# A change to a kernel

A Trainium2 kernel in Tile. Each change is traced through the code before it is run; then its result is given, and at the end why.

## The inputs

From the reference program:

~~~python
D_MODEL = 1024
BATCH = 1
SEQ = 1024
DEPTH = 1
DEC_BATCH = 8
DEC_SEQ = 8
PAST_LEN = 8192
PAGE_SIZE = 128
EPS = 1e-6
POOL_WINDOWS = (2, 4, 8, 16)
N_POOL_GROUPS = len(POOL_WINDOWS)
D_POOL = D_MODEL // 2
POOL_GROUP = D_POOL // N_POOL_GROUPS
POOL_BUF = max(POOL_WINDOWS) - 1
SSM_EXPAND = 2
D_INNER = SSM_EXPAND * D_MODEL
HEAD_DIM = 64
N_HEADS = D_INNER // HEAD_DIM
N_BC_GROUPS = 4
HEADS_PER_GROUP = N_HEADS // N_BC_GROUPS
D_STATE = 128
CONV_W = 4
D_XBC = D_INNER + 2 * N_BC_GROUPS * D_STATE
CHUNK = 128
N_BRANCH = 2
SPLITS = (D_POOL, 2 * D_POOL, 2 * D_POOL + D_INNER, 2 * D_POOL + D_INNER + D_XBC,
          2 * D_POOL + D_INNER + D_XBC + N_HEADS)
IN_COLS = 2 * D_POOL + D_INNER + D_XBC + N_HEADS + N_BRANCH * D_MODEL
kernel_name = "pool_ssd_gated_hybrid_step"
_drawn_inputs = setup_inputs
def setup_inputs(seed: int = 0) -> dict:
    key = jax.random.key(seed)
    ks = jax.random.split(key, 24)
    nrm = lambda k, shape, s: jax.random.normal(k, shape, jnp.float32) * s
    dt0 = jnp.exp(jax.random.uniform(ks[13], (DEPTH, N_HEADS), jnp.float32, np.log(1e-3), np.log(1e-1)))
    return {
        "x_prompt": nrm(ks[0], (BATCH, SEQ, D_MODEL), 1.0),
        "x_sample": nrm(ks[1], (DEC_BATCH, DEC_SEQ, D_MODEL), 1.0),
        "state_pool": nrm(ks[2], (DEPTH, DEC_BATCH, POOL_BUF, D_POOL), 1.0),
        "state_conv": nrm(ks[3], (DEPTH, DEC_BATCH, CONV_W - 1, D_XBC), 1.0),
        "state_ssm": nrm(ks[4], (DEPTH, DEC_BATCH, N_HEADS, HEAD_DIM, D_STATE), 0.5),
        "c_prompt": nrm(ks[5], (BATCH, D_MODEL), 1.0),
        "c_sample": nrm(ks[6], (DEC_BATCH, D_MODEL), 1.0),
        "w_ada": nrm(ks[7], (DEPTH, D_MODEL, 3 * D_MODEL), 0.5 * D_MODEL ** -0.5),
        "b_ada": nrm(ks[8], (DEPTH, 3 * D_MODEL), 0.02),
        "norm_g": 1.0 + nrm(ks[9], (DEPTH, D_MODEL), 0.05),
        "w_in": nrm(ks[10], (DEPTH, D_MODEL, IN_COLS), D_MODEL ** -0.5),
        "conv_w": nrm(ks[11], (DEPTH, CONV_W, D_XBC), CONV_W ** -0.5),
        "conv_b": nrm(ks[12], (DEPTH, D_XBC), 0.02),
        "dt_bias": dt0 + jnp.log(-jnp.expm1(-dt0)),
        "a_log": jnp.log(jax.random.uniform(ks[14], (DEPTH, N_HEADS), jnp.float32, 1.0, 16.0)),
        "d_skip": 1.0 + nrm(ks[15], (DEPTH, N_HEADS), 0.1),
        "ssm_norm_g": 1.0 + nrm(ks[16], (DEPTH, D_INNER), 0.05),
        "pool_w": nrm(ks[17], (DEPTH, N_POOL_GROUPS, POOL_GROUP, POOL_GROUP), POOL_GROUP ** -0.5),
        "pool_scale": 1.0 + nrm(ks[18], (DEPTH, D_POOL), 0.1),
        "w_pool_out": nrm(ks[19], (DEPTH, D_POOL, D_MODEL), D_POOL ** -0.5),
        "w_ssm_out": nrm(ks[20], (DEPTH, D_INNER, D_MODEL), D_INNER ** -0.5),
        "w_o": nrm(ks[21], (DEPTH, D_MODEL, D_MODEL), D_MODEL ** -0.5),
        "final_g": 1.0 + nrm(ks[22], (D_MODEL,), 0.05),
    }
def setup_inputs(seed=0):
    import zlib
    import numpy as np
    out = dict(_drawn_inputs(seed))
    spreads = {}
    factors = {'d_skip': 8.0, 'ssm_norm_g': 7.011, 'pool_scale': 5.987}
    for name, (base, spread) in spreads.items():
        noise = np.random.default_rng([zlib.crc32(name.encode()), seed]).standard_normal(out[name].shape)
        drawn = base * np.exp(spread * noise) if base else spread * noise
        out[name] = __import__('jax').numpy.asarray(drawn.astype(out[name].dtype))
    for name, factor in factors.items():
        out[name] = (out[name] * factor).astype(out[name].dtype)
    return out
~~~

## The kernel

This version passes the check below. Parts that the changes do not touch are left out, as marked.

~~~python
from contextlib import ExitStack
import concourse.bass as bass
import concourse.tile as tile
from concourse import mybir
from concourse.masks import make_identity
from concourse._compat import with_exitstack
F32 = mybir.dt.float32
F32R = mybir.dt.float32r
AF = mybir.ActivationFunctionType
ALU = mybir.AluOpType
PSUM = bass.MemoryType.PSUM
DRAM = bass.MemoryType.DRAM
PRI = 0
PRIO = 2000
PW = (1,)
RAW = 3
# ... lines 17 to 24 left out
P = 128
D = 1024
KT = D // P
SEQ = 1024
NB = 8
NS = 64
T = SEQ + NS
DI = 2048
NH = 32
# ... lines 34 to 36 left out
CH = 128
NC = SEQ // CH
EPS = 1e-6
C_UP, C_ZP, C_Z, C_X, C_DT, C_G = 0, 512, 1024, 3072, 6144, 6176
# ... lines 41 to 44 left out
HF, SB = T // 2, T // 4
# ... lines 46 to 53 left out
):
    nc = tc.nc
    uid = [0]
    def nm(s):
        uid[0] += 1
        return f"{s}_{uid[0]}"
    cp = ctx.enter_context(tc.tile_pool(name="cp", bufs=1))
    wp = ctx.enter_context(tc.tile_pool(name="wp", bufs=3))
    sm = ctx.enter_context(tc.tile_pool(name="sm", bufs=2))
# ... lines 63 to 66 left out
    def open_(name, bufs, side="left"):
        cm = tc.tile_pool(name=name, bufs=bufs, side=side, reuse_waits="tile")
# ... lines 69 to 71 left out
        for _ in range(n):
# ... lines 73 to 75 left out
    pa = open_("pa", 1)
    right = tc.tile_pool(name="tf", bufs=1, side="right", reuse_waits="tile")
# ... lines 78 to 82 left out
    def PB():
        return psB.tile([P, 512], F32, tag="ps", name=nm("ps"))
    def PA():
        return psA.tile([P, 512], F32, tag="mm", name=nm("mm"))
    def const(shape, name, dt=F32):
        return cp.tile(shape, dt, tag=name, name=name)
    load = nc.sync.dma_start
    store_ = nc.scalar.dma_start
    mm = nc.tensor.matmul
    act = nc.scalar.activation
    V = nc.vector
    ident = const([P, P], "ident")
# ... lines 95 to 97 left out
    nc.gpsimd.affine_select(blk, blk, [[-8, NB]], ALU.is_ge, 0.0, base=0, channel_multiplier=1)
    nc.gpsimd.affine_select(blk, blk, [[8, NB]], ALU.is_ge, 0.0, base=7, channel_multiplier=-1)
    ones = const([P, P], "ones")
    nc.gpsimd.memset(ones, 1.0)
    eps = const([P, 1], "eps")
    nc.gpsimd.memset(eps, EPS)
    rc = const([P, 15], "rc")
    for t in range(15):
        nc.gpsimd.memset(rc[:, t:t + 1], 1.0 / (t + 1))
# ... lines 107 to 113 stand in the diff
    store_(vb[40:44, :], pool_scale[0].rearrange("(m p) -> m p", p=P))
    act(c9, c9, AF.Silu)
    scT = const([P, KT, 32], "scT")
    nc.gpsimd.memset(scT, 0.0)
    ps = PB()
    for k in range(KT):
        nc.tensor.transpose(ps[:, k * 9:k * 9 + 9], c9[:, k * P:(k + 1) * P], ident[:9, :9])
    V.tensor_copy(scT[:, :, 0:9], ps[:, :72].rearrange("p (k b) -> p k b", b=9))
    vT = const([P, 44], "vT")
    ps = PB()
    nc.tensor.transpose(ps[:, :44], vb, ident[:44, :44])
    V.tensor_copy(vT, ps[:, :44])
    V.tensor_scalar(vT[:, 8:16], vT[:, 8:16], 1.0, None, ALU.add)
    pscl = vT[:, 40:44]
    def split(raw, ncols=P):
        hi = wp.tile([P, 4, P], F32R, tag="whi", name=nm("whi"), bufs=4)
        lo = wp.tile([P, 4, P], F32R, tag="wlo", name=nm("wlo"), bufs=4)
        act(hi[:, :, :ncols], raw[:, :, :ncols], AF.Copy)
        nc.gpsimd.tensor_tensor(lo[:, :, :ncols], raw[:, :, :ncols], hi[:, :, :ncols].bitcast(F32), ALU.subtract)
# ... lines 133 to 145 stand in the diff
    def wcols(c0):
        return lambda: prep(w_in[0, :, c0:c0 + P], KT)
    xr = []
    ss = const([P, 9], "ss")
    rs = const([P, 9], "rs")
    hh_ = [None] * KT
    hl_ = [None] * KT
    def x_load(i):
        n = P if i < 8 else NS
        xt = HS([P, D])
# ... lines 156 to 160 left out
            sqj = pa.tile([P, D], F32, tag="rawA", name=nm("sqj"), bufs=3)
# ... lines 162 to 180 left out
        for half in range(2):
# ... lines 182 to 185 left out
    def x0_turn(k, after=None):
# ... lines 187 to 199 left out
        for half in range(2):
# ... lines 201 to 211 left out
    for half in range(2):
        mr = pa.tile([P, 256], F32, tag="rawA", name=nm("mr"), bufs=3)
        act(mr, pm[half][:, :256], AF.Copy)
        ps = PB()
# ... lines 216 to 224 left out
    def h_group(g3):
# ... lines 226 to 231 left out
        for k in range(KT):
            t = tf[k][:, o:o + w]
            if g3 == 0:
                hh_[k] = H()
                src = t
            else:
                src = x_turn(g3, k)
            hi = hh_[k][:, o:o + w]
            sc, sh = md[:, 8 + k], md[:, k]
            direct = g3 == 0 and k < DIR
# ... lines 242 to 248 stand in the diff
                                sc[:, 1:9].unsqueeze(2).to_broadcast([P, NB, 8]), ALU.mult)
                V.tensor_tensor(ts_, ts_, sh[:, 1:9].unsqueeze(2).to_broadcast([P, NB, 8]), ALU.add)
            if not direct:
                ins = act(hi, t, AF.Copy)
            if g3 == 0:
                h_ins.append(ins)
# ... lines 255 to 263 left out
    def gemm(w, rh, rl, nk, done, blocks=GB):
        for _ in gemm_(w, rh, rl, nk, done, blocks):
            pass
    def gemm_(w, rh, rl, nk, done, blocks=GB):
        for o, n in blocks:
            ps = PA()
            for k in range(nk):
                hi, lo = w[k // 4]
                a, b = hi[:, k % 4, :], lo[:, k % 4, :]
                mm(ps[:, :n], a, rh[k][:, o:o + n], start=(k == 0), stop=False)
                mm(ps[:, :n], a, rl[k][:, o:o + n], start=False, stop=False)
                mm(ps[:, :n], b, rh[k][:, o:o + n], start=False, stop=(k == nk - 1))
            with tc.high_priority(PRI):
                done(o, n, ps)
            yield
    dtb = const([P, 2], "dtb")
# ... lines 280 to 293 stand in the diff
        nc.tensor.transpose(ps[:, 120:136], dx.rearrange("m h r -> m (h r)"), ident[:16, :16])
        V.tensor_copy(cvT, ps[:, :120])
        V.tensor_copy(Dv, ps[:, 120:136])
    def dram(name, shape):
        return dr.tile(list(shape), F32, tag=name, name=name)
    acs_d, E_d, dts_d = dram("acs_d", [NH, T]), dram("E_d", [NH, T]), dram("dts_d", [P, T])
    gs_d = [dram(f"gs{m}", [P, T]) for m in range(8)]
    gp_d = [dram(f"gp{m}", [P, T]) for m in range(8)]
    m1_d = [dram(f"m1{m}", [P, T]) for m in range(8)]
    yp_d = [dram(f"yp{m}", [P, T]) for m in range(4)]
# ... lines 304 to 312 left out
    def combine():
# ... lines 314 to 317 left out
        def part(lst, k, src, gps=False):
# ... lines 319 to 334 left out
    def pair_w(c0, c1, pri):
        def run():
            with tc.high_priority(pri):
                raws = []
                for j in range(2):
                    r = pa.tile([P, 4, 2, P], F32, tag="rawA", name=nm("rawA"), bufs=3)
                    rows_ = w_in[0, j * 512:(j + 1) * 512]
                    if c1 == c0 + P:
                        load(r, rows_[:, c0:c0 + 2 * P].rearrange("(k p) (t c) -> p k t c", p=P, c=P))
                    else:
                        for t, c in enumerate((c0, c1)):
                            load(r[:, :, t], rows_[:, c:c + P].rearrange("(k p) c -> p k c", p=P))
                    raws.append(r)
                b11, b12, b21, b22 = raws[0][:, :, 0], raws[0][:, :, 1], raws[1][:, :, 0], raws[1][:, :, 1]
                def diff(eng, x, y):
                    t = raw_()
                    eng.tensor_tensor(t, x, y, ALU.subtract)
                    return t
                w = [split(b11)]
                t1 = diff(V, b12, b11)
                t2 = diff(V, b22, t1)
                w.append(split(t2))
                w += [split(diff(nc.gpsimd, b22, b12)), split(t1), split(b21), split(diff(nc.gpsimd, t2, b21)), split(b22)]
            return w
        return run
# ... lines 360 to 372 left out
    def strassen(w, d0, d1):
        def tmp(tag):
            return pa.tile([P, 2, SB], F32, tag=tag, name=nm(tag))
        def add(x, y):
            return lambda s, p: V.tensor_tensor(y[:, s], x[:, s], p, ALU.add)
        def out(d, o, x, buf, op=ALU.add):
            def use(s, p):
                def put(dst, a=0, b=SB, v=lambda t: t):
                    V.tensor_tensor(dst, v(x[:, s, a:b]), v(p[:, a:b]), op)
                d(o + SB * s, SB, put, buf)
            return use
        def fourth(s, p):
            out(d1, HF, u3, c2)(s, p)
            add(u2, u2)(s, p)
        s1, u2, u3, c2 = tmp("s1"), tmp("u2"), tmp("u3"), tmp("c2")
        product(w[0], a_part(0, 0), lambda s, p: act(s1[:, s], p, AF.Copy))
        yield
        product(w[1], s_part(S2), add(s1, u2))
        yield
        product(w[2], s_part(S3), add(u2, u3))
        yield
        product(w[3], s_part(S1), fourth)
        yield
        product(w[4], a_part(0, 1), out(d0, 0, s1, s1))
        yield
        product(w[5], a_part(1, 1), out(d0, HF, u3, u3, ALU.subtract))
        yield
        product(w[6], lambda k, s: (hh_[k][:, HF + SB * s:HF + SB * s + SB], hl_[k][:, HF + SB * s:HF + SB * s + SB]),
                out(d1, 0, u2, u2))
# ... lines 402 to 414 stand in the diff
            act(buf[:, s], buf[:, s], func)
            if s:
# ... lines 417 to 425 stand in the diff
            ps = PA()
            for kk in range(2):
# ... lines 428 to 434 stand in the diff
            store_(dts_d[:, o:o + n], s[:, :n])
    gas = []
    def GA(shape):
        return gas[0].tile(list(shape), F32, tag="GA", name=nm("GA"), bufs=7)
    def small(shape, tag, bufs):
        return gas[0].tile(list(shape), F32, tag=tag, name=nm(tag), bufs=bufs)
# ... lines 441 to 450 stand in the diff
            if e < n:
                comb(us[:, :, 15:23], e, n, lambda t: t.rearrange("p (b t) -> p b t", t=8))
        yield done
        V.memset(up[:, 0:15], 0.0)
        ps = PB()
        nc.tensor.transpose(ps[:, :120], stp, ident[:120, :120])
# ... lines 457 to 464 stand in the diff
        o15, o64 = [sm.tile([n, P], F32, tag="o27", name=nm("o15")) for n in (15, NS)]
        act(o15, ps[:15, :P], AF.Copy)
        act(o64, ps[:NS, P:2 * P], AF.Copy)
        store_(new_pool_p[0, 0, :, gi * P:(gi + 1) * P], o15)
        store_(new_pool_s[0, :, 7:15, gi * P:(gi + 1) * P], o64)
        a = up
        av = us
        for l in range(L):
# ... lines 473 to 475 left out
            bv = small([P, NB, 23], "bv", 2)
            V.tensor_tensor(b[:, o0:], a[:, o0:15 + SEQ], a[:, o0 - st:15 + SEQ - st], ALU.add)
            V.tensor_tensor(bv[:, :, o0:], av[:, :, o0:], av[:, :, o0 - st:23 - st], ALU.add)
            a, av = b, bv
        wn = WINS[gi]
        d = GA([P, T])
        V.scalar_tensor_tensor(d[:, :SEQ], a[:, 15:], 1.0 / wn, up[:, 15:], ALU.mult, ALU.subtract)
        e = sm.tile([P, 15], F32, tag="edge", name=nm("edge"), bufs=1)
        V.tensor_tensor(e[:, :wn - 1], a[:, 15:15 + wn - 1], rc[:, :wn - 1], ALU.mult)
# ... lines 485 to 490 stand in the diff
            mm(ps[:, :n], pwt, d[:, o:o + n], start=True, stop=True)
# ... lines 492 to 502 stand in the diff
        tags = iter(("s1", "u2", "u3", "c2", "s1", "u2"))
        def sink(dst):
            def done(o, n, ps):
                buf = pa.tile([P, HF], F32, tag=next(tags), name=nm("g0"))
                act(buf[:, :n], ps[:, :n], AF.Sigmoid)
                store_(dst[:, o:o + n], buf[:, :n])
            return done
        dn = [sink(gs_d[0]), sink(gs_d[1])]
        for bi in range(3):
            if bi:
                h_group(bi)
            for t in range(2):
# ... lines 515 to 525 stand in the diff
        def done(o, n, comb, buf):
            e = min(o + n, SEQ) - o
            comb(rp[:, 3 + o:3 + o + e], 0, e)
            if e < n:
                comb(seg[:, :, 3:11], e, n, lambda t: t.rearrange("p (b t) -> p b t", t=8))
        yield done
        t27 = sm.tile([P, 27], F32, tag="t27", name=nm("t27"))
        nc.gpsimd.tensor_copy(t27.rearrange("p (s t) -> p s t", t=3),
                              rp[:, SEQ:SEQ + 99].rearrange("p (s t) -> p s t", t=11)[:, :, 0:3])
        ps = PB()
# ... lines 536 to 539 left out
        store_(new_conv_s[0, :, :, mc * P:(mc + 1) * P], o27[3:27])
        n = CW_ - 3
        d = GA([P, CW_])
        act(d[:, :n], rp[:, 0:n], AF.Identity, scale=cvT[:, mc:mc + 1], bias=cvT[:, 96 + mc:97 + mc])
        for k in range(1, 4):
            V.scalar_tensor_tensor(d[:, :n], rp[:, k:k + n], cvT[:, 24 * k + mc:24 * k + mc + 1], d[:, :n],
                                   ALU.mult, ALU.add)
        s64 = sm.tile([P, NB, 8], F32, tag="rsm", name=nm("s64"))
        act(d[:, :SEQ], d[:, :SEQ], AF.Silu)
# ... lines 549 to 554 stand in the diff
        nc.gpsimd.memset(maskS, 1.0)
        nc.gpsimd.affine_select(maskS, maskS, [[8, NB], [1, 8]], ALU.is_ge, 0.0, base=0, channel_multiplier=-1)
        nc.gpsimd.affine_select(maskS, maskS, [[-8, NB], [0, 8]], ALU.is_ge, 0.0, base=0, channel_multiplier=1)
        nc.gpsimd.tensor_copy(blkS.rearrange("p (b i) -> p b i", i=8), blk.unsqueeze(2).to_broadcast([NS, NB, 8]))
        for rr in range(3):
            nc.gpsimd.tensor_copy(blk3[32 * rr:32 * rr + 32], blk[:32, 0:4])
        F = 9 * NH
        s0 = sp.tile([P, 8 * P], F32, tag="dec", name="s0", bufs=2)
        s1 = sp.tile([P, NS], F32, tag="bt", name="s1", bufs=2)
        load(s0, dts_d[:, :SEQ])
# ... lines 565 to 570 stand in the diff
            if c0 == 8:
                V.memset(ps[NS:, :P], 0.0)
            cs = range(c0, min(c0 + 4, 9))
            for c in cs:
                n = P if c < 8 else NS
                nc.tensor.transpose(ps[:n, (c - c0) * P:(c - c0 + 1) * P], s0[:, c * P:c * P + n] if c < 8 else s1, ident)
            V.tensor_reduce(x[:, c0 * NH:(c0 + len(cs)) * NH].rearrange("p (c h) -> p c h", h=NH),
                            ps[:, :len(cs) * P].rearrange("p (c r h) -> p c h r", r=4, h=NH),
                            axis=mybir.AxisListType.X, op=ALU.add)
# ... lines 580 to 588 left out
        for kk in (15, 13, 11, 9, 7, 5, 3):
            V.scalar_tensor_tensor(p, p, 1.0 / kk, s2, ALU.add, ALU.mult)
        V.scalar_tensor_tensor(p, p, 1.0, e, ALU.add, ALU.mult)
        dt = dtT.rearrange("p c h -> p (c h)")
        V.scalar_tensor_tensor(dt, p, 2.0, r, ALU.mult, ALU.add)
        A = sp.tile([P, NH], F32, tag="A", name="A", bufs=1)
        load(A, a_log[0].partition_broadcast(P))
        with tc.issue_after(e_ins.ins):
            act(A, A, AF.Exp)
# ... lines 598 to 603 stand in the diff
        pt = PB()
        mm(pt[:, :256], ones, a[:, :256], start=True, stop=True)
        mm(pt[:NS, 256:F], blkS, a[:NS, 256:F], start=True, stop=True)
        ac = acT.rearrange("p c h -> p (c h)")
        wd = wdT.rearrange("p c h -> p (c h)")
        for n, f in ((P, slice(0, 256)), (NS, slice(256, F))):
            V.tensor_copy(ac[:n, f], pa_[:n, f])
            V.tensor_tensor(wd[:n, f], pt[:n, f], ac[:n, f], ALU.subtract)
            act(wd[:n, f], wd[:n, f], AF.Exp, scale=-1.0)
            V.tensor_tensor(wd[:n, f], wd[:n, f], dt[:n, f], ALU.mult)
        sel3 = sp.tile([NS, 2, 3, 32], F32, tag="hst", name="sel3", bufs=2)
# ... lines 615 to 625 stand in the diff
            ps = PB()
            for c in cs:
                m = P if c < 8 else NS
                nc.tensor.transpose(ps[:NH, (c - c0) * P:(c - c0) * P + m], acT[:m, c, :], ident[:m, :m])
            at = sp.tile([P, 512], F32, tag="xd", name=nm("at"), bufs=2)[:NH]
            V.tensor_copy(at[:, :n], ps[:NH, :n])
            store_(acs_d[:, c0 * P:c0 * P + n], at[:, :n])
# ... lines 633 to 639 stand in the diff
        if c < NC:
            nc.gpsimd.affine_select(dec, dec, [[0, 8], [1, P]], ALU.is_ge, FAR, base=0, channel_multiplier=-1)
        else:
# ... lines 643 to 648 stand in the diff
        S = P if c < NC else NS
        for hh in range(2):
            load(E2[64 * hh:64 * hh + 64],
                 E_d[8 * g:8 * g + 8, c * P:c * P + S].rearrange("(q h) t -> h q t", h=2)[hh].partition_broadcast(64))
    def inner(xd, dec, S):
        pi = PB()
        for h in range(8):
            q, hh = divmod(h, 2)
            mm(pi[64 * hh:64 * hh + 64, q * S:(q + 1) * S], xd[:S, h, :], dec[:S, h], start=True, stop=True)
        return pi[:, :4 * S].rearrange("p (q i) -> p q i", i=S)
    def spt(shape, tag, bufs, dt=F32):
        return sp.tile(list(shape), dt, tag=tag, name=nm(tag), bufs=bufs)
    def ssd_samples(g):
        S = NS
        xb = spt([P, 6, NS], "hst", 2)
        load(xb, xbc_d[g][:, :, SEQ:])
        Bf, Cf = xb[:, 4], xb[:, 5]
        E2 = spt([P, 4, NS], "hst", 2)
# ... lines 667 to 672 stand in the diff
            h0 = spt([P, 4, P], "h0", 3)
            load(h0, state_ssm[0, 4 * hf:4 * hf + 4, 8 * g + 2 * q:8 * g + 2 * q + 2].rearrange("b h p n -> (h p) b n"))
            h0s[j] = h0
        h0_load(0)
        yield
        px = PB()
        for q in range(4):
            nc.tensor.transpose(px[:S, q * P:(q + 1) * P], xb[:, q], ident)
        pc = PB()
        mm(pc[:S, :S], Bf, Cf, start=True, stop=True)
        xd = spt([P, 8, 64], "xd", 2)
        V.tensor_tensor(xd[:S], px[:S].rearrange("p (h d) -> p h d", d=64),
                        dtT[:S, NC, 8 * g:8 * g + 8].unsqueeze(2).to_broadcast([S, 8, 64]), ALU.mult)
        V.tensor_tensor(dec, dec, pc[:S, :S].unsqueeze(1).to_broadcast([S, 8, S]), ALU.mult)
        h0_load(1)
        yield
# ... lines 689 to 694 stand in the diff
                "p q (r i) -> p q r i", i=32)
            nc.gpsimd.tensor_copy(rep, xb[:, 0:5, 32 * hf:32 * hf + 32].unsqueeze(2).to_broadcast([P, 5, 3, 32]))
            px = PB()
            for q in range(4):
                nc.tensor.transpose(px[:96, q * P:(q + 1) * P], rep[:, q].rearrange("p r i -> p (r i)"), ident)
            pb = PB()
            nc.tensor.transpose(pb[:96, :P], rep[:, 4].rearrange("p r i -> p (r i)"), ident)
# ... lines 702 to 706 left out
            act(xh[:96], xsf[:96], AF.Copy)
            V.tensor_tensor(xh[64:96], xsf[64:96], xh[64:96].bitcast(F32), ALU.subtract)
            bx = spt([P, P], "bt", 2, F32R)
            act(bx[:96], pb[:96, :P], AF.Copy)
            V.tensor_tensor(bx[32:64], pb[32:64, :P], bx[32:64].bitcast(F32), ALU.subtract)
            Bb = spt([P, 4, P], "dec", 2, F32R)
            V.tensor_tensor(Bb[:96], bx[:96].bitcast(F32).unsqueeze(1).to_broadcast([96, 4, P]),
                            blk3.unsqueeze(2).to_broadcast([96, 4, P]), ALU.mult)
# ... lines 715 to 720 stand in the diff
                if q < 4:
                    j = 4 * hf + q
                    if j + 2 < 8:
                        h0_load(j + 2)
                    pt = PB()
                    for b in range(4):
                        nc.tensor.transpose(pt[:, b * P:(b + 1) * P], h0s[j][:, b, :], ident)
                    hts[q] = spt([P, 512], ("hT", "yt")[q % 2], 1)
                    act(hts[q], pt, AF.Copy)
                if q > 0:
# ... lines 731 to 737 left out
                    pu = PB()
                    mm(pu, xh[:96, r * P:(r + 1) * P], Bb[:96].rearrange("p b n -> p (b n)"), start=True, stop=True)
                    for b in range(4):
                        cc_ = 32 * hf + 8 * b + 7
                        V.scalar_tensor_tensor(h0[:, b, :], h0[:, b, :], E2[:, r, cc_:cc_ + 1],
                                               pu[:, b * P:(b + 1) * P], ALU.mult, ALU.add)
                    store_(new_ssm_s[0, 4 * hf:4 * hf + 4, 8 * g + 2 * r:8 * g + 2 * r + 2]
                           .rearrange("b h p n -> (h p) b n"), h0)
                if q < 4:
# ... lines 747 to 752 stand in the diff
            tn = spt([P, 4, P], "yt", 1)[:, :, :32]
            V.tensor_tensor(tn.rearrange("p q (b i) -> p q b i", i=8),
                            pn.rearrange("p (q b i) -> p q b i", q=4, i=32)[:, :, :, 0:8],
                            E2[:, :, 32 * hf:32 * hf + 32].rearrange("p q (b i) -> p q b i", i=8), ALU.mult)
            th = t[:, :, 32 * hf:32 * hf + 32]
            V.tensor_tensor(th, th, tn, ALU.add)
            yield
        store_(ys_d[g], t)
# ... lines 761 to 767 left out
    def upair(gi):
        return pair(C_UP + gi * P, C_ZP + gi * P, u_unit(gi), zp_unit(gi))
    def gpair(c0, func, d):
        return pair(c0, c0 + P, to_dram(func, d[0]), to_dram(func, d[1]), PRIO if c0 == C_Z else PRI)
    zpairs = [gpair(C_Z + m * P, AF.Silu, (z_d[m // 4][:, m % 4], z_d[m // 4][:, m % 4 + 1])) for m in range(0, 16, 2)]
    gpairs = [gpair(C_G + m * P, AF.Sigmoid, gp_d[m:m + 2]) for m in range(0, 8, 2)]
    gpairs += [gpair(C_G + D + m * P, AF.Sigmoid, gs_d[m:m + 2]) for m in range(2, 8, 2)]
    light = zpairs + gpairs
    heavy = [upair(3)]
    for g in range(NG):
# ... lines 778 to 784 stand in the diff
        nxt = 0
        done_w = 0
        for i, (pf, run) in enumerate(units):
            if pf is not None:
                while nxt < len(widx) and nxt <= done_w + ahead:
                    pend[widx[nxt]] = units[widx[nxt]][0]()
                    nxt += 1
                done_w += 1
                it = run(pend.pop(i))
                for _ in it or ():
                    if beside is not None:
# ... lines 796 to 801 stand in the diff
        out, j = [], 0
        for i, u in enumerate(main):
            out.append(u)
            e = (i + 1) * len(side) // len(main)
            out += side[j:e]
            j = e
        return out
    def to_conv():
        nonlocal right
        right.__exit__(None, None, None)
        right = tc.tile_pool(name="ga", bufs=1, side="right", reuse_waits="tile")
        gas.append(right.__enter__())
    def to_ssd():
        nonlocal right, sd, sp, mask, maskS, blkS, dtT, acT, wdT, wd3, blk3, Elb
        right.__exit__(None, None, None)
        sd_cm = tc.tile_pool(name="sd", bufs=1, side="right", reuse_waits="tile")
        sd = sd_cm.__enter__()
        right_all.append(sd_cm)
        def one(shape, name):
            return sd.tile(shape, F32, tag=name, name=name, bufs=1)
        mask, maskS, blkS = one([P, P], "mask"), one([NS, NB, 8], "maskS"), one([NS, NS], "blkS")
        dtT, acT, wdT = one([P, 9, NH], "dtT"), one([P, 9, NH], "acT"), one([P, 9, NH], "wdT")
# ... lines 824 to 831 stand in the diff
    x_norm(1)
    x_norm(2)
# ... lines 834 to 852 stand in the diff
    close(3)
    right.__exit__(None, None, None)
    gp = open_("gp", 8)
    gq = open_("gq", 2)
    cl = open_("cl", 2)
    right = tc.tile_pool(name="ck", bufs=2, side="right", reuse_waits="tile")
    ck = right.__enter__()
    def G(shape=(P, T), dt=F32):
        return gp.tile(list(shape), dt, tag="G", name=nm("G"))
    def R(shape=(P, T), dt=F32):
        return gq.tile(list(shape), dt, tag="R", name=nm("R"), bufs=2)
    ny = [1]
    def Y4(dt=F32R):
        ny[0] += 1
        return (gq if ny[0] // 2 % 2 else gp).tile([P, 4, T], dt, tag="Y", name=nm("Y"), bufs=2)
# ... lines 868 to 911 stand in the diff
            y = R()
            load(y, yp_d[gi])
            act(ph[:, gi], y, AF.Copy)
            V.tensor_tensor(pl[:, gi], y, ph[:, gi].bitcast(F32), ALU.subtract)
        ph_.extend(ph[:, gi] for gi in range(4))
        pl_.extend(pl[:, gi] for gi in range(4))
    ph_, pl_ = [], []
    def P_unit(m):
        def run(w):
            sg = R()
            load(sg, gp_d[m])
            def done(o, n, ps):
                V.tensor_tensor(sg[:, o:o + n], ps[:, :n], sg[:, o:o + n], ALU.mult)
            yield from gemm_(w, ph_, pl_, 4, done)
            store_(m1_d[m], sg)
# ... lines 927 to 929 left out
    def ckt(shape, tag, bufs=2):
# ... lines 931 to 944 left out
    def sample_end(g):
        sz = ckt([P, 4, P], "sz")[:, :, :NS]
        load(sz, z_d[g][:, :, SEQ:])
        v = ckt([P, 4, P], "v")[:, :, :NS]
        load(v, ys_d[g])
        finish(g, SEQ, NS, v, sz)
    def chunk(g, c):
        o = c * P
        xb = ckt([P, 6, P], "xb", 3)
        load(xb, xbc_d[g][:, :, o:o + P])
        Bf, Cf = xb[:, 4], xb[:, 5]
# ... lines 956 to 961 stand in the diff
        sz = ckt([P, 4, P], "sz")
        load(sz, z_d[g][:, :, o:o + P])
        px = PB()
        for q in range(4):
            nc.tensor.transpose(px[:, q * P:(q + 1) * P], xb[:, q], ident)
        pbc = PB()
        nc.tensor.transpose(pbc[:, :P], Bf, ident)
        mm(pbc[:, P:2 * P], Bf, Cf, start=True, stop=True)
# ... lines 970 to 1006 left out
        if c == NC - 1:
            pt = PB()
            for q in range(4):
                nc.tensor.transpose(pt[:, q * P:(q + 1) * P], hn[:, q * P:(q + 1) * P], ident)
            fo = ckt([P, 4, P], "fo", 1)
            act(fo, pt.rearrange("p (q n) -> p q n", n=P), AF.Copy)
            store_(new_ssm_p[0, 0, 8 * g:8 * g + 8].rearrange("(q h) p n -> (h p) q n", h=2), fo)
    def S_unit(g, m, done):
        def run(w):
# ... lines 1016 to 1022 stand in the diff
            def done(o, n, ps, a=acc[m]):
                act(a[:, o:o + n], ps[:, :n], AF.Copy)
        else:
            def done(o, n, ps, a=acc[m]):
                V.tensor_tensor(a[:, o:o + n], ps[:, :n], a[:, o:o + n], ALU.add)
        return done
# ... lines 1029 to 1036 stand in the diff
    left = iter(())
    def pieces():
        ws = {}
        nxt = 0
        for i, (pf, run) in enumerate(prods):
            while nxt < len(prods) and nxt <= i + 1:
                ws[nxt] = prods[nxt][0]()
# ... lines 1044 to 1062 stand in the diff
            next(seq[i + 1])
        products(i + 0.4)
        next(seq[i], None)
        if i % NC == 3:
# ... lines 1067 to 1072 stand in the diff
    right.__exit__(None, None, None)
    right_all.pop().__exit__(None, None, None)
    close(1)
    mp = ctx.enter_context(tc.tile_pool(name="mp", bufs=8, side="right", reuse_waits="tile"))
    mq = open_("mq", 5)
    def M(shape=(P, T), dt=F32):
        return mq.tile(list(shape), dt, tag="m", name=nm("m"))
    def M8(shape, dt=F32R):
        return mp.tile(list(shape), dt, tag="m8", name=nm("m8"))
    rstd = sq_acc
    for o, n in BLK:
        ps = PB()
# ... lines 1085 to 1092 left out
    def wo_prep(k, mem):
        if k < 4:
            hi, lo = w4[0][:, k, :D], w4[1][:, k, :D]
        else:
            hi, lo = mem((P, D), F32R), mem((P, D), F32R)
        for half in range(2):
            c = slice(half * 512, half * 512 + 512)
            raw = raw_([P, 512])
            load(raw, w_o[0, k * P:(k + 1) * P, c])
            act(hi[:, c], raw, AF.Copy)
# ... lines 1103 to 1109 stand in the diff
            for part in wo[k]:
                for half in range(2):
                    mm(pso[half], sh, part[:, half * 512:half * 512 + 512],
                       start=(k == 0 and part is wo[k][0]), stop=(k == 7 and part is wo[k][1]))
        samples.append(sample_mm)
        hi, lo = mem((P, SEQ), F32R), mem((P, SEQ), F32R)
        for o, n in (((0, 384), (384, 384), (768, 256)) if k == 7 else ((0, SEQ),)):
            act(hi[:, o:o + n], acc[k][:, o:o + n], AF.Copy)
# ... lines 1118 to 1136 left out
    def tail_unit(m):
        pf, run_ = S_unit(3, m, m_done)
        def run(w):
            for _ in run_(w):
                pass
            if m < 5:
                wo_prep(m, M)
            if m < 7:
                m_split(m, M8 if m < 4 else G)
            if m < 5:
                with tc.high_priority(PRIO):
                    samples[m]()
# ... lines 1149 to 1160 left out
    def w2k(tag):
        return wp.tile([P, 512], F32, tag=tag, name=nm("half"), bufs=4)
# ... lines 1163 to 1170 left out
    for half in range(2):
# ... lines 1172 to 1181 left out
        for half in range(2):
# ... lines 1183 to 1187 left out
        for half in range(2):
# ... lines 1189 to 1193 left out
        ps = PB()
# ... lines 1195 to 1198 left out
        for half in range(2):
# ... lines 1200 to 1213 left out
        for j, (c0, cw) in enumerate(cuts):
# ... lines 1215 to 1250 left out
def kernel(**inputs):
# ... lines 1252 to 1256 left out
    for name in _INS:
        a = _np.ascontiguousarray(inputs[name])
        arrays[f"in_{name}"] = a
        args.append(nc.dram_tensor(f"in_{name}", a.shape, mybir.dt.from_np(a.dtype), kind="ExternalInput").ap())
    for i, (shape, dtype) in enumerate(_OUTS):
        dt = mybir.dt.from_np(_np.dtype(dtype))
        args.append(nc.dram_tensor(f"out_{i}", shape, dt, kind="ExternalOutput").ap())
# ... lines 1264 to 1267 left out
~~~

## The check

Each version is built for the chip and then run in the instruction-level simulator with its race detector on. The run must end, and the outputs must be finite and agree with the reference within bounds. A version can fail by a data race, a semaphore race, a deadlock, NaN or inf, wrong values, a read of memory that it has not written, or a refusal by the build. The simulator fills memory that was never written with NaN and refuses most reads of bytes that still belong to an earlier tile. Tile gives a tile its slot at its first write; tiles of one tag take their slots in the order in which the code first writes them, while other ready work may be reordered; a deadlock over slots is found when the kernel is built. The race detector takes semaphore waits and drains, with what follows from them, as order. Queue order serves between TensorE's matmuls and transposes, except in the row-tile case below; on another engine it does not order a compute instruction's write after an earlier compute instruction's read, whatever the distance. It also counts as data races, when nothing orders them, two engines on one PSUM bank and 32-partition quadrant, reads included; two matmuls from different row tiles of one tiling mode into one bank and quadrant; and two Pool instructions in which different Q7 cores both read or both write the same 16 partitions, the cores being counted from each operand's start partition. A wait on an engine's compute instruction covers its earlier compute instructions. Most reads of SBUF or PSUM bytes last written under another tensor's name are refused, padding included.

## Change 1, to the kernel above

~~~diff
--- before.py
+++ after.py
@@ -107,7 +107,7 @@
     c9 = HS([NB + 1, D])
     store_(c9[0:1, :], c_prompt)
     store_(c9[1:NB + 1, :], c_sample)
-    vb = sm.tile([44, P], F32, tag="stc", name="vb")
+    vb = sm.tile([44, P], F32, tag="stc", name="vb", bufs=4)
     store_(vb[0:16, :], b_ada[0, 0:2048].rearrange("(m p) -> m p", p=P))
     store_(vb[16:24, :], norm_g[0].rearrange("(m p) -> m p", p=P))
     store_(vb[24:40, :], ssm_norm_g[0].rearrange("(m p) -> m p", p=P))
@@ -133,13 +133,16 @@
         return hi, lo
     def raw_(shape=(P, 4, P)):
         return wp.tile(list(shape), F32, tag="raw", name=nm("raw"), bufs=RAW)
-    def prep(src, nk, gain=None):
+    def prep(src, nk, gain=None, on_act=False):
         out = []
         with tc.high_priority(PRI):
             for k0 in range(0, nk, 4):
                 raw = raw_()
                 load(raw, src[k0 * P:(k0 + 4) * P, :].rearrange("(k p) c -> p k c", p=P))
-                if gain is not None:
+                if on_act:
+                    for k in range(4):
+                        act(raw[:, k], raw[:, k], AF.Copy, scale=gain[:, k:k + 1])
+                elif gain is not None:
                     nc.gpsimd.tensor_tensor(raw, raw, gain.unsqueeze(2).to_broadcast([P, 4, P]), ALU.mult)
                 out.append(split(raw))
         return out
@@ -242,7 +245,10 @@
             if direct:
                 ins = act(hi, src[:, :w], AF.Identity, scale=sc[:, 0:1], bias=sh[:, 0:1])
             with (tc.issue_after(los[k - TLAG].ins) if k - TLAG in los and g3 == 0 else ExitStack()):
-                V.tensor_scalar(t[:, :e], src[:, :e], sc[:, 0:1], sh[:, 0:1], ALU.mult, ALU.add)
+                if g3 and k % 2:
+                    act(t[:, :e], src[:, :e], AF.Identity, scale=sc[:, 0:1], bias=sh[:, 0:1])
+                else:
+                    V.tensor_scalar(t[:, :e], src[:, :e], sc[:, 0:1], sh[:, 0:1], ALU.mult, ALU.add)
             if e < w:
                 ts_ = t[:, e:w].rearrange("p (b i) -> p b i", i=8)
                 V.tensor_tensor(ts_, src[:, e:w].rearrange("p (b i) -> p b i", i=8),
@@ -280,14 +286,14 @@
     Dv = const([P, 16], "Dv")
     cvT = pa.tile([P, 120], F32, tag="cvT", name="cvT")
     def late_loads():
-        va = sm.tile([120, P], F32, tag="stc", name="va")
+        va = sm.tile([120, P], F32, tag="stc", name="va", bufs=4)
         load(va[0:96, :], conv_w[0].rearrange("k (m p) -> (k m) p", p=P))
         load(va[96:120, :], conv_b[0].rearrange("(m p) -> m p", p=P))
         V.memset(dtb, 0.0)
         load(dtb[0:NH, 0:1], dt_bias[0].rearrange("(h o) -> h o", o=1))
         dk = sm.tile([16, 2], F32, tag="rsm", name="dk")
         load(dk, d_skip[0].rearrange("(m h) -> m h", h=2))
-        dx = sm.tile([16, 2, 64], F32, tag="stc", name="dx")
+        dx = sm.tile([16, 2, 64], F32, tag="stc", name="dx", bufs=4)
         V.tensor_copy(dx, dk.unsqueeze(2).to_broadcast([16, 2, 64]))
         ps = PB()
         nc.tensor.transpose(ps[:, :120], va, ident[:120, :120])
@@ -402,13 +408,25 @@
     def pair(c0, c1, f0, f1, pri=PRI):
         def run(w):
             its = [f0, f1]
-            yield from strassen(w, *[next(it) for it in its])
+            for n, _ in enumerate(strassen(w, *[next(it) for it in its])):
+                if n == 2:
+                    while later:
+                        next(later.pop(0), None)
+                yield
             yield
             for it in its:
-                for _ in it:
-                    pass
-        return (pair_w(c0, c1, pri), run)
+                next(it, None)
+            later.extend(its)
+        get_w = pair_w(c0, c1, pri)
+        def ws():
+            w = get_w()
+            for it in (f0, f1):
+                next(it)
+            return w
+        return (ws, run)
+    later = []
     def to_dram(func, dst):
+        yield
         def done(o, n, comb, buf):
             s = (o % HF) // SB
             comb(buf[:, s])
@@ -417,9 +435,8 @@
                 store_(dst[:, o + n - HF:o + n], buf.rearrange("p s n -> p (s n)"))
         yield done
     def dt_w():
-        raw = [raw_() for _ in range(2)]
-        for i in range(2):
-            load(raw[i][:, :, :NH], w_in[0, i * 512:(i + 1) * 512, C_DT:C_DT + NH].rearrange("(k p) c -> p k c", p=P))
+        raw = pa.tile([P, KT, NH], F32, tag="rawA", name="dtw", bufs=3)
+        load(raw, w_in[0, :, C_DT:C_DT + NH].rearrange("(k p) c -> p k c", p=P))
         return raw
     def dt_unit(w):
         for i, (o, n) in enumerate(BLK):
@@ -428,7 +445,7 @@
                 for part in (hh_, hl_):
                     for r in range(4):
                         k = 4 * kk + r
-                        mm(ps[32 * r:32 * r + 32, :n], w[kk][:, r, :NH], part[k][:, o:o + n].bitcast(F32),
+                        mm(ps[32 * r:32 * r + 32, :n], w[:, k, :], part[k][:, o:o + n].bitcast(F32),
                            start=(kk == 0 and part is hh_), stop=(kk == 1 and part is hl_))
             s = pa.tile([P, HF], F32, tag=("s1", "u2", "u3")[i], name=nm("dts"))
             act(s[:, :n], ps[:, :n], AF.Identity, bias=dtb[:, 0:1])
@@ -441,10 +458,13 @@
     yp_ = [None] * 4
     def u_unit(gi):
         L = gi + 1
+        stp = sm.tile([120, P], F32, tag="stc", name=nm("stp"), bufs=4)
+        load(stp, state_pool[0, :, :, gi * P:(gi + 1) * P].rearrange("b t c -> (b t) c"))
+        pwt = sm.tile([P, P], F32, tag="stc", name=nm("pwt"), bufs=4)
+        load(pwt, pool_w[0, gi])
+        yield
         up = GA([P, 15 + SEQ])
         us = small([P, NB, 23], "us", 1)
-        stp = sm.tile([120, P], F32, tag="stc", name=nm("stp"))
-        load(stp, state_pool[0, :, :, gi * P:(gi + 1) * P].rearrange("b t c -> (b t) c"))
         def done(o, n, comb, buf):
             e = min(o + n, SEQ) - o
             comb(up[:, 15 + o:15 + o + e], 0, e)
@@ -457,8 +477,6 @@
         V.tensor_copy(us[:, :, 0:15], ps[:, :120].rearrange("p (b t) -> p b t", t=15))
         u64 = sm.tile([P, NB, 8], F32, tag="rsm", name=nm("u64"))
         nc.gpsimd.tensor_copy(u64, us[:, :, 15:23])
-        pwt = sm.tile([P, P], F32, tag="stc", name=nm("pwt"))
-        load(pwt, pool_w[0, gi])
         ps = PB()
         nc.tensor.transpose(ps[:15, :P], up[:, SEQ:SEQ + 15], ident)
         nc.tensor.transpose(ps[:NS, P:2 * P], u64.rearrange("p b t -> p (b t)"), ident)
@@ -485,6 +503,7 @@
         V.tensor_tensor(d[:, :wn - 1], e[:, :wn - 1], up[:, 15:15 + wn - 1], ALU.subtract)
         V.scalar_tensor_tensor(d[:, SEQ:].rearrange("p (b t) -> p b t", t=8), av[:, :, 15:], 1.0 / wn,
                                us[:, :, 15:], ALU.mult, ALU.subtract)
+        yield
         y = GA([P, T])
         for o, n in BLK:
             ps = PB()
@@ -492,11 +511,13 @@
             act(y[:, o:o + n], ps[:, :n], AF.Copy, scale=pscl[:, gi:gi + 1])
         yp_[gi] = y
     def zp_unit(gi):
+        yield
         sz = GA([P, T])
         def done(o, n, comb, buf):
             comb(sz[:, o:o + n])
             act(sz[:, o:o + n], sz[:, o:o + n], AF.Silu)
         yield done
+        yield
         V.tensor_tensor(sz, yp_[gi], sz, ALU.mult)
         store_(yp_d[gi], sz)
     def first_unit(w):
@@ -515,11 +536,12 @@
                 gemm(w[t], hh_, hl_, KT, dn[t], blocks=(BLK[bi],))
     CW_ = SEQ + 3 + 11 * NB
     def conv_unit(mc, dst):
+        stc = sm.tile([24, P], F32, tag="stc", name=nm("stc"), bufs=4)
+        load(stc, state_conv[0, :, :, mc * P:(mc + 1) * P].rearrange("b t c -> (b t) c"))
+        yield
         rp = GA([P, CW_ + 8])
         seg = rp[:, SEQ + 3:CW_].rearrange("p (b t) -> p b t", t=11)
         V.memset(rp[:, 0:3], 0.0)
-        stc = sm.tile([24, P], F32, tag="stc", name=nm("stc"))
-        load(stc, state_conv[0, :, :, mc * P:(mc + 1) * P].rearrange("b t c -> (b t) c"))
         ps = PB()
         nc.tensor.transpose(ps[:, :24], stc, ident[:24, :24])
         act(seg[:, :, 0:3], ps[:, :24].rearrange("p (b t) -> p b t", t=3), AF.Copy)
@@ -549,6 +571,37 @@
         act(s64, d[:, SEQ + 3:CW_].rearrange("p (b t) -> p b t", t=11)[:, :, 0:8], AF.Silu)
         store_(dst[:, :SEQ], d[:, :SEQ])
         store_(dst[:, SEQ:], s64.rearrange("p b t -> p (b t)"))
+    gate_d = dram("gate_d", [NB + 1, D])
+    sel9 = const([P, NB + 1], "sel9")
+    nc.gpsimd.tensor_tensor(sel9, ident[:, 0:9], ident[:, 32:41], ALU.add)
+    nc.gpsimd.tensor_tensor(sel9, sel9, ident[:, 64:73], ALU.add)
+    nc.gpsimd.tensor_tensor(sel9, sel9, ident[:, 96:105], ALU.add)
+    def gate_unit(half):
+        c = slice(2 * D + half * 512, 2 * D + half * 512 + 512)
+        def ws():
+            out = []
+            for j in range(4):
+                w = GA([P, 2, 512])
+                load(w, w_ada[0, 2 * j * P:(2 * j + 2) * P, c].rearrange("(k p) c -> p k c", p=P))
+                out.append(w)
+            bg = small([NB + 1, 512], "bg", 1)
+            load(bg, b_ada[0, c].partition_broadcast(NB + 1))
+            return out, bg
+        def run(w):
+            w, bg = w
+            pg = PB()
+            for kk in range(2):
+                for r in range(4):
+                    k = 4 * kk + r
+                    mm(pg[32 * r:32 * r + 32, :], scT[:, k, :], w[k // 2][:, k % 2], start=(kk == 0), stop=(kk == 1))
+            gs = pa.tile([P, 512], F32, tag="c2", name=nm("gs"))
+            act(gs, pg, AF.Copy)
+            yield
+            ps = PB()
+            mm(ps[:NB + 1, :], sel9, gs, start=True, stop=True)
+            V.tensor_tensor(bg, ps[:NB + 1, :], bg, ALU.add)
+            store_(gate_d[:, half * 512:half * 512 + 512], bg)
+        return (ws, run)
     def dt_end():
         nc.gpsimd.memset(mask, 1.0)
         nc.gpsimd.affine_select(mask, mask, [[1, P]], ALU.is_ge, 0.0, base=0, channel_multiplier=-1)
@@ -565,6 +618,7 @@
         load(s1, dts_d[:, SEQ:])
         def tmp(tag, bufs):
             return sp.tile([P, 512], F32, tag=tag, name=nm(tag), bufs=bufs)[:, :F]
+        yield
         x = tmp("xd", 2)
         for c0 in (0, 4, 8):
             ps = PB()
@@ -598,6 +652,10 @@
         a = q
         V.tensor_tensor(a.rearrange("p (c h) -> p c h", h=NH), dtT,
                         A.unsqueeze(1).to_broadcast([P, 9, NH]), ALU.mult)
+        yield
+        yield
+        yield
+        yield
         pa_ = PB()
         mm(pa_[:, :256], mask, a[:, :256], start=True, stop=True)
         mm(pa_[:NS, 256:F], maskS.rearrange("p b i -> p (b i)"), a[:NS, 256:F], start=True, stop=True)
@@ -615,11 +673,13 @@
         for hf in range(2):
             nc.gpsimd.tensor_copy(sel3[:, hf], ident[:NS, 32 * hf:32 * hf + 32].unsqueeze(1).to_broadcast([NS, 3, 32]))
         wdt = wdT[:NS, 8, :]
+        act(Elb.rearrange("p c h -> p (c h)"), pt[:, :256], AF.Exp, scale=-1.0)
+        yield
+        yield
         ps = PB()
         for hf in range(2):
             mm(ps[:96, hf * NH:(hf + 1) * NH], sel3[:, hf].rearrange("p r i -> p (r i)"), wdt, start=True, stop=True)
         V.tensor_copy(wd3.rearrange("p a h -> p (a h)"), ps[:96, :2 * NH])
-        act(Elb.rearrange("p c h -> p (c h)"), pt[:, :256], AF.Exp, scale=-1.0)
         for c0 in range(0, 9, 4):
             cs = range(c0, min(c0 + 4, 9))
             n = sum(P if c < 8 else NS for c in cs)
@@ -633,7 +693,7 @@
             E = sp.tile([P, 512], F32, tag="h0", name=nm("E"), bufs=3)[:NH]
             act(E[:, :n], at[:, :n], AF.Exp, scale=-1.0)
             store_(E_d[:, c0 * P:c0 * P + n], E[:, :n])
-    SSTEPS = 13
+    SSTEPS = 18
     def decays(dec, g, c):
         S = P if c < NC else NS
         load(dec, acs_d[8 * g:8 * g + 8, c * P:c * P + S].partition_broadcast(S))
@@ -643,6 +703,8 @@
             dS = dec.rearrange("p h (b i) -> p h b i", i=8)
             nc.gpsimd.affine_select(dS, dS, [[0, 8], [8, NB], [1, 8]], ALU.is_ge, FAR, base=0, channel_multiplier=-1)
             nc.gpsimd.affine_select(dS, dS, [[0, 8], [-8, NB], [0, 8]], ALU.is_ge, FAR, base=0, channel_multiplier=1)
+    def exps(dec, g, c):
+        S = P if c < NC else NS
         for h in range(8):
             act(dec[:, h], dec[:, h], AF.Exp, bias=acT[:S, c, 8 * g + h:8 * g + h + 1], scale=-1.0)
     def load_E(E2, g, c):
@@ -667,6 +729,7 @@
         load_E(E2, g, NC)
         dec = spt([P, 8, P], "dec", 2)[:NS, :, :NS]
         decays(dec, g, NC)
+        exps(dec, g, NC)
         h0s = {}
         def h0_load(j):
             hf, q = divmod(j, 4)
@@ -689,6 +752,7 @@
         t = spt([P, 4, P], "xd", 2)[:, :, :NS]
         for q in range(4):
             act(t[:, q], xb[:, q], AF.Copy, scale=Dv[:, 4 * g + q:4 * g + q + 1])
+        yield
         V.tensor_tensor(t, inner(xd, dec, S), t, ALU.add)
         for hf in range(2):
             rep = spt([P, 5, 2, 3, 16], "yt", 1).rearrange("p q a r i -> p q (a r i)").rearrange(
@@ -715,6 +779,7 @@
             cz = spt([P, 4, 32], "cz", 2)
             V.memset(cz, 0.0)
             V.tensor_copy(cz[:, :, 0:8], Cf[:, 32 * hf:32 * hf + 32].rearrange("p (b i) -> p b i", i=8))
+            yield
             po = None
             hts = {}
             for q in range(5):
@@ -747,6 +812,7 @@
                     yield
             yo = spt([P, 512], "hT", 1)
             act(yo, po, AF.Copy)
+            yield
             pn = PB()
             for q in range(4):
                 nc.tensor.transpose(pn[:, q * P:(q + 1) * P], yo[:, q * P:(q + 1) * P], ident)
@@ -778,7 +844,7 @@
         heavy += [xpair(g, 0), xpair(g, 1), bcpair(g)]
         if g < 3:
             heavy.append(upair(2 - g))
-    LAST = 6
+    LAST = 8
     def run_units(units, ahead=1, beside=None):
         pend = {}
         widx = [i for i, u in enumerate(units) if u[0] is not None]
@@ -796,6 +862,8 @@
                         beside()
             else:
                 run(None)
+        while later:
+            next(later.pop(0), None)
     def plain(f):
         return (None, lambda w: f())
     def weave(main, side):
@@ -824,8 +892,9 @@
         wd3, blk3, Elb = one([96, 2, NH], "wd3"), one([96, 4], "blk3"), one([P, NC, NH], "Elb")
         right = tc.tile_pool(name="sp", bufs=2, side="right", reuse_waits="tile")
         sp = right.__enter__()
-        with tc.high_priority(PRIO):
-            dt_end()
+        dt_steps.append(dt_end())
+        next(dt_steps[0])
+    dt_steps = []
     right_all = []
     sd = sp = mask = maskS = blkS = dtT = acT = wdT = wd3 = blk3 = Elb = None
     h_group(0)
@@ -834,19 +903,21 @@
     units = [(lambda: w_first, first_unit), plain(late_loads), (dt_w, dt_unit), plain(combine), plain(to_conv), light[0]]
     units.append(plain(lambda: load(new_pool_s[0, :, 0:7, :], state_pool[0, :, 8:15, :])))
     units += weave(heavy, light[1:-LAST])
+    for at in (9, 14):
+        units.insert(at, gate_unit(at // 10))
     units.append(plain(to_ssd))
     run_units(units)
     side = iter([it for g in range(NG) for it in [ssd_samples(g)] * SSTEPS])
-    done_ = [0.0, 0]
+    due, made_ = [0.0], [0]
+    FIRST = 8
     def samples_beside():
-        done_[0] += 4 * SSTEPS / (7 * LAST - 9)
-        if done_[0] > 0:
-            while done_[1] < done_[0]:
-                done_[1] += 1
-                it = next(side, None)
-                if it is not None:
-                    next(it, None)
-    done_[0] = -4 * SSTEPS * 8 / (7 * LAST - 9)
+        due[0] += 1
+        if due[0] <= FIRST:
+            next(dt_steps[0], None)
+            return
+        while made_[0] < (due[0] - FIRST) * 4 * SSTEPS / (7 * LAST - FIRST - 2):
+            made_[0] += 1
+            next(next(side, iter(())), None)
     run_units(light[-LAST:], 1, samples_beside)
     for it in side:
         next(it, None)
@@ -868,44 +939,6 @@
     sq_acc = gq.tile([P, T], F32, tag="sq", name="sq_acc", bufs=1)
     acc = [None] * 8
     yh, yl = [None] * NG, [None] * NG
-    gate_d = dram("gate_d", [NB + 1, D])
-    gate_r = dram("gate_r", [4, NB + 1, D])
-    g4 = []
-    pg = [None]
-    def gate_w(i):
-        half, kk = divmod(i, 2)
-        out = []
-        for r in range(4):
-            tag = ("raw", "raw", "whi", "wlo")[r]
-            raw = wp.tile([P, 512], F32, tag=tag, name=nm("gw"), bufs=RAW if r < 2 else 4)
-            k = 4 * kk + r
-            load(raw, w_ada[0, k * P:(k + 1) * P, 2 * D + half * 512:2 * D + half * 512 + 512])
-            out.append(raw)
-        return out
-    def gate_part(i):
-        half, kk = divmod(i, 2)
-        def run(w):
-            if kk == 0:
-                pg[0] = PB()
-            for r in range(4):
-                mm(pg[0][32 * r:32 * r + 32, :], scT[:, 4 * kk + r, :], w[r], start=(kk == 0), stop=(kk == 1))
-            if kk:
-                if half == 0:
-                    g4.append(G([P, D]))
-                act(g4[0][:, half * 512:half * 512 + 512], pg[0], AF.Copy)
-                if half:
-                    gate_end()
-            yield
-        return (lambda: gate_w(i), run)
-    def gate_end():
-        bg = G([NB + 1, D])
-        load(bg, b_ada[0, 2 * D:3 * D].partition_broadcast(NB + 1))
-        for r in range(4):
-            store_(gate_r[r], g4[0][32 * r:32 * r + NB + 1, :])
-            gr = G([NB + 1, D])
-            load(gr, gate_r[r])
-            nc.gpsimd.tensor_tensor(bg, bg, gr, ALU.add)
-        store_(gate_d, bg)
     def p_split():
         ph, pl = Y4(), Y4()
         for gi in range(4):
@@ -956,6 +989,8 @@
         dec = ckt([P, 8, P], "dec", 3)
         decays(dec, g, c)
         yield
+        exps(dec, g, c)
+        yield
         if c > 0:
             E2 = ckt([P, 4, P], "E2")
             load_E(E2, g, c)
@@ -1016,7 +1051,7 @@
             rh = [yh[g][:, q] for q in range(4)]
             rl = [yl[g][:, q] for q in range(4)]
             yield from gemm_(w, rh, rl, 4, done(m))
-        return (lambda: prep(w_ssm_out[0, g * 512:(g + 1) * 512, m * P:(m + 1) * P], 4, vT[:, 24 + 4 * g:28 + 4 * g]), run)
+        return (lambda: prep(w_ssm_out[0, g * 512:(g + 1) * 512, m * P:(m + 1) * P], 4, vT[:, 24 + 4 * g:28 + 4 * g], g == 3), run)
     def s_done(m):
         if acc[m] is None:
             acc[m] = G()
@@ -1029,8 +1064,6 @@
     prods = []
     for m in range(8):
         prods.append(P_unit(m))
-        if m % 2:
-            prods.append(gate_part(m // 2))
     for g in range(NG - 1):
         prods += [S_unit(g, m, s_done) for m in range(8)]
     made = 0
@@ -1044,19 +1077,15 @@
                 nxt += 1
             yield from run(ws.pop(i))
     pc_ = pieces()
-    HOLD = 2.0
-    steps = [(0, 0), (8 + HOLD, 28), (16 + HOLD, 52), (24 + HOLD, 76), (32 + HOLD, 100)]
+    RATE = 2.56
     def products(t):
         nonlocal made
-        for (t0, n0), (t1, n1) in zip(steps, steps[1:]):
-            if t0 <= t <= t1:
-                due = n0 + (n1 - n0) * (t - t0) / (t1 - t0)
-        while made < due:
+        while made < RATE * t:
             next(pc_, None)
             made += 1
     p_split()
     seq = [chunk(g, c) for g in range(NG) for c in range(NC)]
-    for i in (0, 1, 2, 0):
+    for i in (0, 1, 2, 0, 1, 0):
         next(seq[i])
     for i in range(len(seq)):
         if i + 1 < len(seq):
@@ -1067,6 +1096,8 @@
             sample_end(i // NC)
         if i + 3 < len(seq):
             next(seq[i + 3])
+        if i + 2 < len(seq):
+            next(seq[i + 2])
         products(i + 1.0)
     for _ in pc_:
         pass
@@ -1103,7 +1134,7 @@
             (V if k > 4 and half else nc.gpsimd).tensor_tensor(lo[:, c], raw, hi[:, c].bitcast(F32), ALU.subtract)
         wo[k] = (hi, lo)
     def m_split(k, mem):
-        sh = sm.tile([P, P], F32R, tag="stc", name=nm("sh"))
+        sh = sm.tile([P, P], F32R, tag="stc", name=nm("sh"), bufs=4)
         act(sh[:, 0:NS], acc[k][:, SEQ:], AF.Copy)
         V.tensor_tensor(sh[:, NS:P], acc[k][:, SEQ:], sh[:, 0:NS].bitcast(F32), ALU.subtract)
         def sample_mm():
~~~

### Trace

1. Hunks in order.
- `vb`, `va`, `dx`, `stp`, `pwt`, `stc`, `sh`: tag `stc` goes from 2 to 4 slots.
- `prep`: `on_act` scales `raw` on ScalarE, used for group 3.
- `h_group`: odd k of blocks 1 and 2 do the affine on ScalarE.
- `pair`, `later`, `to_dram`, `u_unit`, `zp_unit`, `conv_unit`: loads move into the weight prefetch, and tails move into the next pair.
- `dt_w`/`dt_unit`: one `rawA` tile [P, 8, 32] replaces two `raw` tiles.
- `gate_unit`, `sel9`, `gate_d`: the gate moves to the conv phase, with 4 `GA` tiles, `bg`, tag `c2` and `PB`. The old `gate_w/part/end` go.
- `dt_end` becomes a generator; the `Elb` exp moves up; `SSTEPS` 18; `LAST` 8; `samples_beside` is rewritten.
- `exps` splits from `decays`; `chunk` gains a step; `RATE` replaces `steps`.

2. `prep`: `raw` is [P,4,P] and `gain` is `vT[:, 24+4g:28+4g]`, so k = 0..3 is in range. `act(..., AF.Copy, scale=[P,1])` is a form already used with `pscl`. In place on one engine; Tile orders it before `split` reads. Same product as the Pool multiply. Closed.

3. `h_group`: Identity with scale `sc[:,0:1]` and bias `sh[:,0:1]` equals mult then add. ScalarE may read SBUF or PSUM, so `src` is legal either way. If `src` is PSUM, the VectorE read of `src[:, e:w]` shares a bank with ScalarE; Tile serializes same-bank pairs of a tensor. Closed.

4. Generator counts for pairs. Each unit has a first bare `yield`, reached in `ws()`, then `yield done`, reached by `next(it)` in `run`. `u_unit`: the third `next` runs the pooling up to the `yield` before `y`; the fourth, from `later`, does `y` and sets `yp_[gi]`. `zp_unit`: the third does nothing; the fourth multiplies. `later` pops u before zp, so `yp_[gi]` is set first. `conv_unit` and `to_dram` end at the third. The final `while later` flushes. The last upair (`upair(0)`) is followed by three heavy pairs, so nothing in `later` uses `GA` after `to_ssd`. Closed.

5. `stc` slots. Prefetch is one ahead: `nxt <= done_w + ahead`. While `upair(3)` runs, `stp`, `pwt` and two `stc` of the first xpair are live: 4 of 4. The next two come at the start of the gate unit; they need two slots: `stp` is freed at the upair's end, and the first xpair's two `stc` by the transposes at its start. For `upair(2)`: the prior pair's two are freed early in its run. No cycle.

6. Where do the gate units fall? Index 7 is `upair(3)`, 8 is xpair(0,0), 9 is the gate with `9 // 10 = 0`; index 13 is `upair(2)`, 14 the gate with `14 // 10 = 1`. Both halves are made, after `to_conv` at index 4, so `gas[0]` exists. Gate 0's `ws` runs at the start of unit 8.

7. `GA` has 7 slots; can gate 0 deadlock? First-write order: sz, up, level tiles, d, w0..w3, rp0, rp1, y, then two conv `d`. When rp1 is due, sz, d, w0..w3 and rp0 hold 7. d is freed by the three y matmuls, which need only `pwt`, d and three `PB` tiles, not the y slot. The `PB` holding conv 1's 24-row transpose waits on rp1 meanwhile. So four `PB` tiles suffice to free d, and rp1 enters.

8. Then y waits: sz, w0..w3, rp0, rp1 are 7. The w tiles are freed by gate 0's matmuls, which need `pg`. Ahead of `pg` in the tag stand one `PB` tile of each of the last four products, which need rp and the strassen tiles, and the two `t27` transposes, which need rp, `t27` and `o27`; each `PB` is freed again. With the y tiles holding three, the fourth passes those and then `pg`. Gate matmuls read only `scT` and w, may be reordered earlier, and free four slots; y follows. With four or more `PB` slots there is no cycle; with three there would be. The pool's size is in lines left out.

9. Gate 1: w0..w3, up, sz and the first level tile hold 7. The second level tile waits for w, so for `pg`. `upair(2)`'s two earlier `PB` tiles need `stp`, up, us, u64 and `o27`, and drain. `pg` is reachable. Closed.

10. Gate values. `pg[32r:32r+32]` sums k = r and 4+r, w tile `k // 2`, row `k % 2`, loaded from rows `2jP` on: k = 2j + row. Right. `scT` columns 9..31 were set to zero, so `pg` is finite in all 128 partitions. `sel9` adds identity columns b, 32+b, 64+b, 96+b: the matmul sums the four quadrants. Each quadrant has its own `start`; per the Trainium skill's PSUM page the cleared region is bank × quadrants written, so groups in other quadrants survive. K = 128, hence column tiles only. `bg` is loaded before the add. `gs` fits `c2` (2048 of 2176 bytes). `gate_d` keeps its name for later readers.

11. Pool reads for `sel9`: all operands start at partition 0, so each core reads its own 16 partitions. Closed.

12. `dt_unit`: `w[:, k, :]` with "(k p) c -> p k c" gives the same rows as `w[kk][:, r, :NH]`. `rawA` has 3 slots: dtw plus the next pair's two. Closed.

13. `dt_end` has 1+4+2 = 7 yields. One `next` in `to_ssd`, then `FIRST = 8` calls: call 7 finishes, call 8 is a default None. The samples start at call 9, after `wd3`, `Elb`, `acs_d` and `E_d` are written. Between the yields only pairs run, which use no `sp` tag. `pt` is read by the moved `Elb` exp before the yields. Closed.

14. `SSTEPS`: five yields are added (one after the `t` scaling, two per `hf`), 13 + 5 = 18. Matches, so each generator ends. The splits only delay emission; sample groups still run in sequence.

15. `chunk`: start gives chunk 0 three steps, 1 two, 2 one. Trip i: `next(seq[i+1])` is its third step; `seq[i]` finishes; `seq[i+3]` takes its first, `seq[i+2]` its second. At i = 0: seq1 third, seq3 first, seq2 second; i = 1: seq2 third. Last trips are guarded. `dec` and `xb` keep three live: chunk i+3 first writes after chunk i's last step. Closed.

16. `RATE`: P units are 24 pieces; `run` of S(0,0) reads `yh[0]` at piece 25, made when 2.56t > 24, t = 9.4, after chunk 7 finished. Piece 49: t > 18.75, after chunk 15. Piece 73: t > 28.1, after chunk 23. The rest drain. `Y` reuse: group 1's `yh` takes the slots of `ph`, `pl` while some P pieces are emitted later; those pieces use `PA` and do not need the new `yh`, so they go first. No cycle.

17. Space: `stc` adds 1 KiB and `bg` 2 KiB, and `g4`, `gr` leave `G`; the total cannot be formed.

18. Forecast. Nothing printed gives a race, an unwritten read or a wrong value. The riskiest new access is gate 0's four `GA` loads ahead of rp and y; `mm(pg[32 * r:32 * r + 32, :], scT[:, k, :], ...)` depends on nothing waiting for y, so it releases them, given four `PB` banks. The remaining doubt is that pool's size. A pass is the likelier result.

Verdict before the run: it passes the check (chance of passing: 73 in 100).

### Result

The version passed the check. It also gave the right result on a Trainium2 chip.

## Why change 1 passed

A near version produced NaN or inf:

~~~text
NonfiniteError: ys0_387 has 32768 nan elements, 100%
~~~

From that version to this one:

~~~diff
--- before.py
+++ after.py
@@ -656,4 +656,5 @@
         yield
         yield
+        yield
         pa_ = PB()
         mm(pa_[:, :256], mask, a[:, :256], start=True, stop=True)
@@ -675,4 +676,5 @@
         act(Elb.rearrange("p c h -> p (c h)"), pt[:, :256], AF.Exp, scale=-1.0)
         yield
+        yield
         ps = PB()
         for hf in range(2):
@@ -692,5 +694,5 @@
             act(E[:, :n], at[:, :n], AF.Exp, scale=-1.0)
             store_(E_d[:, c0 * P:c0 * P + n], E[:, :n])
-    SSTEPS = 17
+    SSTEPS = 18
     def decays(dec, g, c):
         S = P if c < NC else NS
~~~

The easiest place to break was the step count of `ssd_samples`. Its output tile `t` leaves only in `store_(ys_d[g], t)`, after the last `yield`, and the side list holds each generator exactly `SSTEPS` times. The draining `for it in side:` adds no further calls.

From the code, the yields are two after the `h0_load` calls, one after the `t` scaling, and per `hf` one after `cz`, four under `if q < 4:`, one after `yo` and one at the end: 2 + 1 + 2 × 7 = 17. The store therefore needs an 18th `next`, and `SSTEPS = 18` supplies it.

The near version kept those yields with `SSTEPS = 17`. Each generator stopped at its last yield and no store was emitted. The message fits: `ys0_387` has 32768 NaN, which is 128 × 4 × 64, likely the whole of `ys_d[0]`, read by `sample_end`.

The two missing yields in `dt_end` only move work: five yields need six calls, and `to_ssd` plus `FIRST = 8` give nine.

The trace in hindsight. The forecast was right. Step 14 decided it: five added yields, 13 + 5 = 18. It rested on the old 13, not on a full count; the count of 17 yields confirms it. 

Step 13 also recounts: seven yields in `dt_end`, finished at call 7 of 8.

Steps 7 and 8 hung on the size of `psB`, which is in lines left out. The pass settles that the build found no slot deadlock with gate 0's four `GA` loads; the claim that three slots would deadlock is not run. Step 17 left the space total open, and the build accepted it. Step 18 named the `GA` loads as riskiest, whereas the near version broke at the count closed in step 14.

To carry over. When yields are added to a generator that is driven a fixed number of times, count all its yields and check that the driver makes one call more, so that the store after the last yield is emitted.
